# A change to a kernel

A Trainium2 kernel in raw Bass. Each change is traced through the code before it is run; then its result is given, and at the end why.

## The inputs

From the reference program:

~~~python
D_MODEL = 1024
BATCH = 1
SEQ = 256
DEPTH = 1
DEC_BATCH = 8
DEC_SEQ = 8
PAST_LEN = 2048
PAGE_SIZE = 128
MIX_WIDTH = D_MODEL
RET_WIDTH = MIX_WIDTH // 2
RET_HEADS = 4
RET_HEAD_DIM = RET_WIDTH // RET_HEADS
MLSTM_WIDTH = MIX_WIDTH - RET_WIDTH
MLSTM_HEADS = 4
MLSTM_HEAD_DIM = MLSTM_WIDTH // MLSTM_HEADS
CONV_WIDTH = 4
CHUNK = 128
ROPE_BASE = 10000.0
N_EXPERTS = 32
TOP_K = 4
D_FF = D_MODEL
SWIGLU_LIMIT = 7.0
SWIGLU_ALPHA = 1.702
EXPERT_BLOCK = 128
N_MOD = 6
EPS = 1e-6
PROJ_SIZES = (RET_WIDTH, RET_WIDTH, RET_WIDTH, RET_WIDTH, 2 * MLSTM_WIDTH, MLSTM_WIDTH, MLSTM_WIDTH, MLSTM_HEADS, MLSTM_HEADS)
PROJ_COLS = sum(PROJ_SIZES)
kernel_name = 'hybrid_retention_mlstm_moe_step'
_drawn_inputs = setup_inputs
def setup_inputs(seed: int = 0) -> dict:
    key = jax.random.key(seed)
    ks = iter(jax.random.split(key, 32))
    f32 = jnp.float32
    def nrm(shape, scale):
        return jax.random.normal(next(ks), shape, f32) * scale
    return {
        'x_prompt': nrm((BATCH, SEQ, D_MODEL), 1.0),
        'x_sample': nrm((DEC_BATCH, DEC_SEQ, D_MODEL), 1.0),
        'c_prompt': nrm((BATCH, D_MODEL), 1.0),
        'c_sample': nrm((DEC_BATCH, D_MODEL), 1.0),
        'state_ret': nrm((DEPTH, DEC_BATCH, RET_HEADS, RET_HEAD_DIM, RET_HEAD_DIM), 0.5),
        'state_mlstm_c': nrm((DEPTH, DEC_BATCH, MLSTM_HEADS, MLSTM_HEAD_DIM, MLSTM_HEAD_DIM), 0.5),
        'state_mlstm_n': nrm((DEPTH, DEC_BATCH, MLSTM_HEADS, MLSTM_HEAD_DIM), 0.5),
        'state_mlstm_m': nrm((DEPTH, DEC_BATCH, MLSTM_HEADS), 1.0),
        'state_conv': nrm((DEPTH, DEC_BATCH, CONV_WIDTH - 1, 2 * MLSTM_WIDTH), 1.0),
        'w_mod': nrm((DEPTH, D_MODEL, N_MOD * D_MODEL), 0.5 * D_MODEL ** -0.5),
        'b_mod': nrm((DEPTH, N_MOD * D_MODEL), 0.02),
        'g_mix': 1.0 + nrm((DEPTH, D_MODEL), 0.02),
        'g_ffn': 1.0 + nrm((DEPTH, D_MODEL), 0.02),
        'w_in': nrm((DEPTH, D_MODEL, PROJ_COLS), D_MODEL ** -0.5),
        'b_igate': nrm((DEPTH, MLSTM_HEADS), 0.1),
        'b_fgate': jnp.linspace(3.0, 6.0, MLSTM_HEADS, dtype=f32)[None, :] + nrm((DEPTH, MLSTM_HEADS), 0.1),
        'w_conv': nrm((DEPTH, CONV_WIDTH, 2 * MLSTM_WIDTH), CONV_WIDTH ** -0.5),
        'b_conv': nrm((DEPTH, 2 * MLSTM_WIDTH), 0.02),
        'g_ret': 1.0 + nrm((DEPTH, RET_HEADS, RET_HEAD_DIM), 0.02),
        'g_mlstm': 1.0 + nrm((DEPTH, MLSTM_HEADS, MLSTM_HEAD_DIM), 0.02),
        'w_out': nrm((DEPTH, MIX_WIDTH, D_MODEL), MIX_WIDTH ** -0.5),
        'w_router': nrm((DEPTH, D_MODEL, N_EXPERTS), D_MODEL ** -0.5),
        'b_router': nrm((DEPTH, N_EXPERTS), 0.01),
        'w_up': nrm((DEPTH, N_EXPERTS, D_MODEL, 2 * D_FF), D_MODEL ** -0.5),
        'b_up': nrm((DEPTH, N_EXPERTS, 2 * D_FF), 0.02),
        'w_down': nrm((DEPTH, N_EXPERTS, D_FF, D_MODEL), D_FF ** -0.5),
        'b_down': nrm((DEPTH, N_EXPERTS, D_MODEL), 0.02),
        'g_final': 1.0 + nrm((D_MODEL,), 0.02),
    }
def setup_inputs(seed=0):
    import zlib
    import numpy as np
    out = dict(_drawn_inputs(seed))
    spreads = {}
    factors = {'g_ffn': 3.414,
     'g_ret': 7.69,
     'g_mlstm': 8.0,
     'b_router': 5.831,
     'b_up': 8.0,
     'b_down': 33.583,
     'g_final': 9.349}
    for name, (base, spread) in spreads.items():
        noise = np.random.default_rng([zlib.crc32(name.encode()), seed]).standard_normal(out[name].shape)
        drawn = base * np.exp(spread * noise) if base else spread * noise
        out[name] = __import__('jax').numpy.asarray(drawn.astype(out[name].dtype))
    for name, factor in factors.items():
        out[name] = (out[name] * factor).astype(out[name].dtype)
    return out
~~~

## The kernel

This version passes the check below. Parts that the changes do not touch are left out, as marked.

~~~python
import numpy as np
import concourse.bass as bass
from concourse import mybir
from contextlib import ExitStack
D = 1024
KD = D // 128
SEQ, NSEQ, TS = 256, 8, 8
NTOK = SEQ + NSEQ * TS
NT = 3
ROWS = [128, 128, 64]
H = 4
HD = 128
NE = 32
# ... lines 14 to 16 left out
PAST = 2048
BIG_BLOCK = 128
SIZES = (32, 64, 128)
ROUNDS = -(-NTOK // BIG_BLOCK)
SLOT = 4096
def log_gamma():
    return np.log1p(-np.exp2(-5.0 - np.arange(H, dtype=np.float32))).astype(np.float32)
def constant_tables():
# ... lines 25 to 43 left out
    pos = np.stack([i, i + 128, PAST + i % TS], 1).astype(f)
# ... lines 45 to 47 left out
    t["sin"] = np.sin(ang).astype(f).reshape(128, NT * 64)
    idx = np.stack([i, i, i % TS], 1).astype(f)
    length = np.array([128, 128, TS], f)
# ... lines 51 to 57 stand in the diff
def gate_selectors():
    s = np.zeros((128, 4, NTOK), np.float32)
    cond = np.concatenate([np.zeros(SEQ, int), 1 + np.arange(NSEQ * TS) // TS])
# ... lines 61 to 63 left out
def build(nc, a):
    F32, BF, I32, U32 = mybir.dt.float32, mybir.dt.bfloat16, mybir.dt.int32, mybir.dt.uint32
    ALU, ACT, AX = mybir.AluOpType, mybir.ActivationFunctionType, mybir.AxisListType
    X = AX.X
    tabs = constant_tables()
# ... lines 69 to 75 stand in the diff
            n = int(np.prod(shape))
            assert off + n <= WORDS, (off, shape)
            v = mem[:, off:off + n]
            if len(shape) == 1:
                return v
            names = "abcd"[:len(shape)]
            return v.rearrange(f"p ({' '.join(names)}) -> p {' '.join(names)}",
                               **{k: s for k, s in zip(names, shape)})
        def at_bf(off, *shape):
            n = int(np.prod(shape))
            v = mem[:, off:off + n // 2].bitcast(BF)
            if len(shape) == 1:
                return v
            names = "abcd"[:len(shape)]
            return v.rearrange(f"p ({' '.join(names)}) -> p {' '.join(names)}",
                               **{k: s for k, s in zip(names, shape)})
# ... lines 92 to 94 left out
        def take(n):
            o = cursor[0]
            cursor[0] += n
            assert cursor[0] <= WORDS, cursor[0]
            return o
# ... lines 100 to 103 left out
        CW = cursor[0] - C0
        def K(name, *shape):
            v = tabs[name]
# ... lines 107 to 115 stand in the diff
              ("ipre", "fpre", "fabs", "b", "g", "M", "mt", "mprev", "wint", "expm", "wk", "btot", "mlast")}
        igf = at(take(16), 16)
        m0all = at(take(32), NSEQ, H)
# ... lines 119 to 129 stand in the diff
        take(33)
        hr = at(take(4), 4)
        mv2 = at(take(8), H, 2)
        top8 = at(take(24), NT, 8)
        idx8 = mem[:, cursor[0]:cursor[0] + 24].bitcast(U32).rearrange("p (t k) -> p t k", t=NT)
        take(24)
        idxf = at(take(24), NT, 8)
        nmax = at(take(4), 4)
        logit = at(take(96), NT, 32)
        pexp = at(take(96), NT, 32)
        ss = at(take(8), 8)
        halves = at(take(4), 4)
        rs = at(take(8), 8)
        B0 = cursor[0]
        o = B0
        hT = at(o, KD, NTOK)
# ... lines 146 to 156 stand in the diff
        acc = yfin; gateA = yfin; o += 3072
        mo = at(o, NT, 512); rg = at(o + 1536, NT, 512); xin = at(o, NT, D)
        h2p = at_bf(o, 3, NT, D); o += 3072
        rq = at(o, NT, 512); crow = at(o, D); o += 1536
        gateF = at(o, NT, D)
        gnorm = at(o, 2, 512)
        xpp = at(o, KD, 3 + SEQ); xps = at(o + KD * (3 + SEQ), KD, NSEQ, 3 + TS)
        o += KD * (3 + SEQ) + KD * NSEQ * (3 + TS)
        o5 = o
        qkT = at(o, KD, NTOK); o += KD * NTOK
# ... lines 167 to 177 stand in the diff
        assert o <= WORDS, o
        o = 4 * SLOT
        S0_near = at(o, 2, NSEQ, HD + 1); bmod = at(o, 12, 128); o += 2 * NSEQ * (HD + 1)
# ... lines 181 to 190 left out
        brows = at(4 * SLOT, 3 * D)
# ... lines 192 to 196 left out
        EARLY = 3
        SPLIT = [(0, 0), (1, 0), (0, 1), (2, 0), (1, 1), (0, 2), (2, 1), (1, 2), (2, 2)]
# ... lines 199 to 203 left out
        def S(name):
            if name not in sems:
                sems[name] = ctx.enter_context(nc.semaphore(name))
            return sems[name]
# ... lines 208 to 220 left out
        def flat(bank0, n):
            return psum[:, bank0:bank0 + -(-n // 512), :].rearrange("p b n -> p (b n)")[:, 0:n]
        def chained(eng, name):
            n = [0]
            def step(ins):
                n[0] += 1
                ins.then_inc(S(name), 1)
                eng.wait_ge(S(name), n[0])
# ... lines 229 to 263 left out
        def tok(t):
            return slice(128 * t, 128 * t + ROWS[t])
        block = ctx.enter_context(nc.Block())
        @block.sync
        def _(sp):
# ... lines 269 to 281 left out
            def load_state(i):
                src = a["state_mlstm_c"] if i >= H else a["state_ret"]
# ... lines 284 to 292 left out
            def expert_chunk(e, c):
                if c < 4:
                    src = a["w_up"][0][e, 256 * c:256 * (c + 1), :].rearrange("(j p) n -> p j n", p=128)
                    dst = at(c * SLOT, 2, 2 * D)
                else:
                    src = a["w_down"][0][e, 512 * (c - 4):512 * (c - 3), :].rearrange("(j p) n -> p j n", p=128)
                    dst = at(c * SLOT, 4, D)
# ... lines 300 to 327 left out
        def _(pe):
# ... lines 329 to 331 left out
            def take_chunk(n):
                pe.wait_ge(loaded[n % 4], 16 * (n // 4 + 1))
                return slot8(n % 4)
# ... lines 335 to 355 left out
            def cumulate():
                pe.wait_ge(S("logf_ready"), 1)
                for t in range(NT):
                    n = ROWS[t]
                    tri = K("tri") if t < 2 else K("triS")
# ... lines 361 to 396 left out
            for n in range(4, 20):
# ... lines 398 to 468 left out
                if name == "rv":
                    for h in range(2 * H):
                        src = (rq, rk)[h // H]
# ... lines 472 to 485 left out
            def scores(g):
                kind, t = GROUPS[g]
                n = ROWS[t]
                src = qkT if kind else rT
# ... lines 490 to 496 left out
            for g, (kind, t) in enumerate(GROUPS):
                n = ROWS[t]
                w = HD + kind
                src = qkT if kind else rT
# ... lines 501 to 553 left out
            pe.transpose(psum[0:4, 0, 128:256], Cst[:, 1, :, HD], ident).then_inc(S("n_rows"), 1)
            def turn_mixed(k, i):
                y = (rg, mo)[k // H]
                if i >= 6:
                    pe.wait_ge(S("evac2"), i - 5)
                for t in range(NT):
                    last = pe.transpose(psum[:, i % 6, tok(t)], y[0:ROWS[t], t, 128 * (k % H):128 * (k % H) + 128],
                                        ident[0:ROWS[t], 0:ROWS[t]])
# ... lines 562 to 573 stand in the diff
            pe.wait_ge(S("y_ready"), 5)
            pe.wait_ge(S("combined"), 6)
            pe.wait_ge(S("n_copied"), 1)
# ... lines 577 to 579 left out
            gate_rows(EARLY, 4)
            pe.wait_ge(S("y_ready"), 6)
# ... lines 582 to 642 stand in the diff
                    for k in range(KD):
                        for part in range(3):
# ... lines 645 to 734 left out
                        pe.wait_ge(S("added"), 3 * its + 2)
                    scatter(its, t)
# ... lines 737 to 742 stand in the diff
                expert(0, e, e, count, count_next)
            most = pe.value_load(counts_i[0:1, NE:NE + 1], min_val=0, max_val=NTOK)
# ... lines 745 to 753 left out
        def _(act):
            for dst, src in ((prow[0:4, :], a["w_conv"][0]), (prow[4:5, :], a["b_conv"]),
                             (prow[5:6, :], a["g_mix"]), (prow[6:7, :], a["g_ffn"]),
                             (prow[7:31, :], a["state_conv"][0].rearrange("b j n -> (b j) n"))):
                act.dma_start(dst, src).then_inc(S("params_in"), 16)
# ... lines 759 to 763 left out
            def evac(name, pairs):
# ... lines 765 to 767 left out
                act.copy(*pairs[-1]).then_inc(S("evacuated"), 1)
# ... lines 769 to 772 left out
            for t in range(4):
                src = a["b_mod"][0].rearrange("(n t j) -> t n j", t=4, j=128)[t]
                act.dma_start(bmod[32 * t:32 * t + 32, :, :], src.partition_broadcast(32)).then_inc(S("bmod_in"), 16)
            act.dma_start(wg[:, :, :], a["w_in"][0][:, 4096:4104].rearrange("(k p) n -> p k n", p=128)).then_inc(S("small_in"), 16)
            act.dma_start(igf[:, 0:4], a["b_igate"][0].partition_broadcast(128)).then_inc(S("small_in"), 16)
            act.dma_start(igf[:, 4:8], a["b_fgate"][0].partition_broadcast(128)).then_inc(S("small_in"), 16)
            act.dma_start(wr[:, :, :], a["w_router"][0].rearrange("(k p) n -> p k n", p=128)).then_inc(S("small_in"), 16)
            act.dma_start(brout, a["b_router"][0].partition_broadcast(128)).then_inc(S("small_in"), 16)
            act.dma_start(m0all[:, :, :], a["state_mlstm_m"][0].partition_broadcast(128)).then_inc(S("small_in"), 16)
            for b in range(NSEQ):
                act.dma_start(m0tok[TS * b:TS * b + TS, :], a["state_mlstm_m"][0][b].partition_broadcast(TS)).then_inc(S("small_in"), 16)
            def evac_mod(n):
                evac(f"mod{n}", [(modr[:, n, :], psum[:, bq(f"mod{n}"), 0:128])])
            def evac_modT(n):
                src = psum[:, bq(f"modT{n}"), 0:128].rearrange("p (t c) -> p t c", t=4)[:, :, 0:9]
# ... lines 788 to 819 left out
            for n in range(4, 20):
# ... lines 821 to 829 left out
                else:
                    for t in range(NT):
                        b = bq(f"{name}_{t}")
                        if name == "mv":
                            def dst(n_, c0, c1):
                                return vaug[0:n_, t, c0 // 128:c1 // 128, 0:128]
                        else:
                            def dst(n_, c0, c1):
                                return DST[name][0:n_, t, c0:c1]
                        if t < 2:
                            src = psum[:, b, :]
                            if name == "mv":
                                src = src.rearrange("p (h e) -> p h e", h=4)
                            evac(f"{name}_{t}", [(dst(128, 0, 512), src)])
                        else:
                            pairs = []
                            for u in range(2):
                                src = psum[64 * u:64 * u + 64, b, 0:256]
                                if name == "mv":
                                    src = src.rearrange("p (h e) -> p h e", h=2)
# ... lines 850 to 892 left out
            act.dma_start(a["m_s"][0], gt["mt"][TS - 1:64:TS, 2, :]).then_inc(S("state_out"), 16)
# ... lines 894 to 897 left out
            for i in range(2 * H):
                act.wait_ge(S("carriedS"), i + 1)
                dst = a["c_s"] if i >= H else a["ret_s"]
# ... lines 901 to 904 left out
            act.copy(tmpB[0:4, 1, :], psum[0:4, 0, 128:256]).then_inc(S("n_copied"), 1)
# ... lines 906 to 910 left out
            act.dma_start(sel.rearrange("p u t -> p (u t)"), a["selectors"]).then_inc(S("sel_in"), 16)
            act.dma_start(x2[:, 0:2, :], a["x_prompt"][0].rearrange("(t p) d -> p t d", p=128)).then_inc(S("x2_in"), 16)
            act.dma_start(x2[0:64, 2, :], a["x_sample"].rearrange("b t d -> (b t) d")).then_inc(S("x2_in"), 16)
            def evac2(i, dst, n, cols=512):
                act.wait_ge(S("proj2"), i + 1)
                act.copy(dst, psum[0:n, i % 6, 0:cols]).then_inc(S("evac2"), 1)
# ... lines 917 to 919 left out
            for t in range(NT):
                for u in range(2):
                    evac2(i, gateA[0:ROWS[t], t, 512 * u:512 * u + 512], ROWS[t])
                    i += 1
            act.wait_ge(S("y_ready"), len(GROUPS))
# ... lines 925 to 953 stand in the diff
                last = act.activation(pexp[0:n, t, :], logit[0:n, t, :], ACT.Exp, bias=nmax[0:n, t:t + 1])
            last.then_inc(S("softmax_exp"), 1)
            def copy_gathered(i, count):
                def copy(slots):
                    act.wait_ge(S("gathered"), i + 1)
                    act.copy(xg[:, :, 0:slots], flat(4, D).rearrange("p (k s) -> p k s", k=KD)[:, :, 0:slots])\
                       .then_inc(S("xg_ready"), 1)
                by_size(act, count, copy)
            def expert(r, e, it, count, count_next):
# ... lines 963 to 968 left out
                def turned(slots):
                    n = 8 * slots
                    act.wait_ge(S("act_turned"), it + 1)
                    act.copy(actT.rearrange("p j s -> p (j s)")[:, 0:n], flat(0, n)).then_inc(S("actT_ready"), 1)
# ... lines 973 to 977 left out
                act.copy(G, psum[:, 7, 0:NTOK]).then_inc(S("G_ready"), 1)
                act.wait_ge(used[4], it + 1)
# ... lines 980 to 988 stand in the diff
                expert(0, e, e, count, count_next)
            most = act.value_load(counts_i[0:1, NE:NE + 1], min_val=0, max_val=NTOK)
# ... lines 991 to 998 left out
            for t in range(NT):
                act.wait_ge(S("x3_ready"), t + 1)
                act.wait_ge(S("squares"), 6 + t)
                act.activation(gt_.rearrange("p u n -> p (u n)")[0:ROWS[t], :], x2[0:ROWS[t], t, :], ACT.Square,
                               accum_out=ss[0:ROWS[t], t:t + 1]).then_inc(S("squares"), 1)
            act.wait_ge(S("y_final"), 2)
            act.dma_start(a["y_prompt"][0].rearrange("(t p) d -> p t d", p=128), x2[:, 0:2, :]).then_inc(S("y_out"), 16)
            act.wait_ge(S("y_final"), 3)
            act.dma_start(a["y_sample"].rearrange("b t d -> (b t) d"), x2[0:64, 2, :]).then_inc(S("y_out"), 16)
# ... lines 1008 to 1011 left out
        def _(pool):
# ... lines 1013 to 1024 left out
            def rstd(out, src, scale):
                step(pool.tensor_scalar(out, src, scale, EPS, ALU.mult, ALU.add))
                return pool.tensor_tensor(out, out, halves[0:out.shape[0], 0:out.shape[1]], ALU.pow)
            def mod_bias(n):
                pool.wait_ge(S("evacuated"), Q[f"mod{n}"] + 1)
                pool.tensor_tensor(modr[:, n, :], modr[:, n, :], bmod[:, n, :], ALU.add).then_inc(S("mod_biased"), 1)
# ... lines 1031 to 1068 left out
            def mask_queries(i):
                q = (qkT if i >= H else rT)[:, i % H, SEQ:NTOK].rearrange("p (b t) -> p b t", b=NSEQ)
                pool.tensor_copy(QM[:, i % 2, :, 0:TS], q).then_inc(S("qmask_ready"), 1)
# ... lines 1072 to 1077 left out
            def head_rstd(g):
                pool.wait_ge(S("moments"), g + 1)
                n = ROWS[GROUPS[g][1]]
                rstd(hr[0:n, :], mv2[0:n, :, 1], 1.0).then_inc(S("head_rstd"), 1)
# ... lines 1082 to 1104 left out
            pool.wait_ge(S("y_ready"), len(GROUPS))
            pool.wait_ge(S("state_out"), 16 * STORES)
            pool.wait_ge(S("S0_out"), 16 * 2 * H)
# ... lines 1108 to 1131 stand in the diff
            def pick_bias(e):
                col = bass.ds(e, 1) if not isinstance(e, int) else slice(e, e + 1)
                pool.tensor_copy(bsel, K("biasrow")[:, col].to_broadcast([128, 128])).then_inc(S("bsel_ready"), 1)
# ... lines 1135 to 1137 left out
            pool.wait_ge(S("counts_ready"), 1)
# ... lines 1139 to 1145 left out
            for t in range(NT):
                pool.wait_ge(S("squares"), 7 + t)
                n = ROWS[t]
                rstd(rs[0:n, t:t + 1], ss[0:n, t:t + 1], 1.0 / D).then_inc(S("rstd3"), 1)
        @block.vector
        def _(dve):
            step = chained(dve, "dve_step")
            TT, TSC, STT = dve.tensor_tensor, dve.tensor_scalar, dve.scalar_tensor_tensor
            dve.wait_ge(S("rstd_ready"), 1)
# ... lines 1155 to 1157 left out
            def modulate(src, coef, n0, g_row, sem):
                step(STT(coef, modT[:, n0 + 8:n0 + 16, :], 1.0,
                         parT[:, :, g_row:g_row + 1].to_broadcast([128, KD, 9]), ALU.add, ALU.mult))
                for k in range(KD):
                    TSC(hT[:, k, 0:SEQ], src[:, k, 0:SEQ], coef[:, k, 0:1], modT[:, n0 + k, 0:1], ALU.mult, ALU.add)
                def seqs(v):
                    return v[:, :, SEQ:NTOK].rearrange("p k (b t) -> p k b t", b=NSEQ)
                def cols(v):
                    return v.unsqueeze(3).to_broadcast([128, KD, NSEQ, TS])
                step(TT(seqs(hT), seqs(src), cols(coef[:, :, 1:9]), ALU.mult))
                TT(seqs(hT), seqs(hT), cols(modT[:, n0:n0 + 8, 1:9]), ALU.add).then_inc(S(sem), 1)
# ... lines 1169 to 1374 left out
            for g in range(len(GROUPS)):
# ... lines 1376 to 1381 left out
                    carry(g + 1)
                norm_end(g)
                if samples:
# ... lines 1385 to 1463 stand in the diff
                    dve.wait_ge(S("gathered"), i)
                sl = K("slots")[:, bass.ds(r * 128, 128)] if not isinstance(r, int) else \
                    K("slots")[:, r * 128:r * 128 + 128]
# ... lines 1467 to 1470 left out
            def expert(r, e, it, count):
# ... lines 1472 to 1482 left out
                def swiglu(slots):
# ... lines 1484 to 1488 left out
                    TSC(g_, gate_in, 7.0, None, ALU.min).then_inc(S("gate_ready"), 1)
                    TSC(l_, lin_in, 7.0, -7.0, ALU.min, ALU.max).then_inc(S("lin_clipped"), 1)
                    dve.wait_ge(S("lin_clipped"), it + 1)
                    dve.wait_ge(S("gate_ready"), it + 1)
                    STT(l_, l_, 1.0, g_, ALU.add, ALU.mult).then_inc(S("lin_gated"), 1)
# ... lines 1494 to 1499 left out
            def add_scattered(it):
                for t in range(NT):
                    dve.wait_ge(S("scattered"), 3 * it + t + 1)
                    v = acc[:, t, :] if t < 2 else acc[:, 2, 0:512]
                    src = flat((6, 4, 6)[t], D if t < 2 else 512)
                    TT(v, v, src, ALU.add).then_inc(S("added"), 1)
                dve.wait_ge(S("added"), 3 * it + 4)
            def finish(its):
# ... lines 1508 to 1513 left out
                for t in range(NT):
                    n = ROWS[t]
                    dve.wait_ge(S("scattered"), 3 * its + t + 1)
                    if t < 2:
                        TT(acc[:, t, :], flat(6 - 2 * t, D), gateF[:, t, :], ALU.mult).then_inc(S("added"), 1)
                        dve.wait_ge(S("added"), 3 * its + 2 + t)
                    else:
                        for u in range(2):
                            cols = slice(512 * u, 512 * u + 512)
                            last = TT(acc[0:64, 2, cols], psum[64 * u:64 * u + 64, 6, :], gateF[0:64, 2, cols], ALU.mult)
# ... lines 1524 to 1530 stand in the diff
                step(TT(pexp[0:n, t, :], pexp[0:n, t, :], route[0:n, t, :], ALU.mult))
                step(dve.reduce_sum(nmax[0:n, t:t + 1], pexp[0:n, t, :], X))
                step(dve.reciprocal(nmax[0:n, t:t + 1], nmax[0:n, t:t + 1]))
                step(TSC(gate[0:n, t, 0:NE], pexp[0:n, t, :], nmax[0:n, t:t + 1], None, ALU.mult))
            for part in range(3):
                dve.wait_ge(S(f"part{part}"), NT)
# ... lines 1537 to 1579 left out
~~~

## The check

Each version is built for the chip and then run in the instruction-level simulator with its race detector on. The run must end, and the outputs must be finite and agree with the reference within bounds. A version can fail by a data race, a semaphore race, a deadlock, NaN or inf, wrong values, a read of memory that it has not written, or a refusal by the build. The simulator fills memory that was never written with NaN and refuses most reads of bytes that still belong to an earlier tile.

## Change 1, to the kernel above

~~~diff
--- before.py
+++ after.py
@@ -51,7 +51,7 @@
     t["qdec"] = np.exp(lg * (idx[:, :, None] + 1)).astype(f).reshape(128, NT * H)
     t["kdec"] = (np.exp(lg * (length[None, :, None] - 1 - idx[:, :, None])) * f(SCALE)).astype(f).reshape(128, NT * H)
     t["seqmask"] = ((i[:, None] // TS) == np.arange(NSEQ)[None, :]).astype(f)
-    t["slots"] = np.tile(np.arange(ROUNDS * 128, dtype=f), (128, 1))
+    t["slots"] = np.tile(np.arange(1, ROUNDS * 128 + 1, dtype=f), (128, 1))
     t["biasrow"] = ((i[:, None] % 32 == np.arange(33)[None, :] % NE) & (i[:, None] // 32 != 1)).astype(f)
     t["eidx"] = np.tile(np.arange(32, dtype=f), (128, 1))
     return {k: np.ascontiguousarray(v.astype(f)) for k, v in t.items()}
@@ -69,7 +69,7 @@
     lg = log_gamma()
     ctx = ExitStack()
     with ctx:
-        WORDS = 53110
+        WORDS = 53200
         mem = ctx.enter_context(nc.sbuf_tensor("mem", [128, WORDS], F32))
         psum = ctx.enter_context(nc.psum_tensor("psum", [128, 8, 512], F32))
         def at(off, *shape):
@@ -107,9 +107,13 @@
             return at(const_off[name], *(shape or (v.shape[1],)))
         ident = K("ident")
         ones = K("ones")
-        cT = at(take(KD * 32), KD, 32)
+        cT_off = take(KD * 32)
+        cT = at(cT_off, KD, 32)
+        P = at_bf(cT_off, NT, 128); bsel = at_bf(cT_off + 192, 128)
         parT = at(take(KD * 32), KD, 32)
-        coefA = at(take(KD * 9), KD, 9)
+        coefA_off = take(KD * 9)
+        coefA = at(coefA_off, KD, 9)
+        tri_bf = at_bf(coefA_off, 128)
         coefF = at(take(KD * 9), KD, 9)
         stat = at(take(160), 160)
         gt = {k: at(take(NT * H), NT, H) for k in
@@ -119,11 +123,13 @@
         m0tok = at(take(4), 4)
         cdec = at(take(64), 2, 32)
         nT = at(take(64), 2, 32)
-        wg = at(take(KD * 8), KD, 8)
+        wg_off = take(KD * 8)
+        wg = at(wg_off, KD, 8)
+        ones_bf = at_bf(wg_off, 128)
         wr = at(take(KD * NE), KD, NE)
         pos = at(take(NT * 33), NT, 33)
         gate = at(take(NT * 33), NT, 33)
-        route = at(take(NT * NE), NT, NE)
+        route = at_bf(take(NT * NE // 2), NT, NE)
         brout = at(take(NE), NE)
         counts = at(take(33), 33)
         counts_i = mem[:, cursor[0]:cursor[0] + 33].bitcast(I32)
@@ -146,11 +152,10 @@
         comb = at(o + 1024, H, HD + 1)
         nrm = at(o + 1540, H, 128)
         xg = at(o, KD, 128)
-        Pg = at(o + 1024, NT, 128); G = at(o + 1408, NTOK); P = at_bf(o + 1728, NT, 128)
-        bsel = at_bf(o + 1920, 128)
+        Pg = at(o + 1024, NT, 128); G = at(o + 1408, NTOK)
         o += KD * NTOK
         modr = at(o, 12, 128)
-        bparts = at_bf(o, 3 * D)
+        yd = at(o, 2, 512)
         o += 1536
         modT = at(o, 48, 9); o += 432
         rk = at(o, NT, 512); rv = at(o + 1536, NT, 512); yfin = at(o, NT, D); prow = at(o + 1536, D)
@@ -167,11 +172,11 @@
         rT = at(o, KD, NTOK); xnT = rT; o += KD * NTOK
         x2 = at(o5 + 296, NT, D)
         sel = at(o5 + 3368, 4, NTOK)
-        xnT2 = at(o5 + 4648, KD, NTOK); lgT = at(o5 + 4648, NTOK)
+        lgT = at(o5 + 4648, NTOK)
         gt_ = at(o5 + 3368, 2, 512); sg = at(o5 + 4392, 2, 512); li = at(o5 + 5416, 2, 512)
-        actT = at(o5 + 6440, KD, 128); yd = at(o5 + 7464, 2, 512)
+        actT = at(o5 + 6440, KD, 128); bparts = at_bf(o5 + 7464, 3 * D)
         gfin = li
-        assert o5 + 7464 + 1024 <= WORDS, o5 + 8488
+        assert o5 + 7464 + 1536 <= WORDS, o5 + 9000
         vaug = at(o, NT, H, HD + 1); o += NT * H * (HD + 1)
         Wm = at(o, NT, H, 128); o += 1536
         tmpA = at(o, H, 128); o += 512
@@ -562,12 +567,19 @@
                 last.then_inc(S("proj2"), 1)
             def gate_rows(i0, n0):
                 i = i0
+                late = i0 > EARLY
                 for t in range(NT):
                     for n in range(2):
-                        if i >= 6:
+                        if late:
+                            if i >= i0 + 2:
+                                pe.wait_ge(S("evac2"), i - 1)
+                            else:
+                                pe.wait_ge(S("residual"), 5 + i - i0)
+                        elif i >= 6:
                             pe.wait_ge(S("evac2"), i - 5)
+                        b = 6 + i % 2 if late else i % 6
                         for u in range(4):
-                            last = pe.matmul(psum[0:ROWS[t], i % 6, 128 * u:128 * u + 128], sel[:, u, tok(t)],
+                            last = pe.matmul(psum[0:ROWS[t], b, 128 * u:128 * u + 128], sel[:, u, tok(t)],
                                              modr[:, n0 + n, :], start=True, stop=True)
                         last.then_inc(S("proj2"), 1)
                         i += 1
@@ -582,61 +594,87 @@
             for k in range(EARLY, KD):
                 turn_mixed(k, k + 6)
             pe.wait_ge(S("evac2"), KD + 6)
-            for t in range(NT):
-                for u in range(2):
-                    i = 2 * t + u
-                    w = take_chunk(20 + u)
-                    if i >= 2:
-                        pe.wait_ge(S("residual"), i - 1)
-                    for k in range(KD):
-                        if t < 2:
-                            last = pe.matmul(psum[:, 6 + u, :], hT[:, k, tok(t)], w[:, k, :],
-                                             start=(k == 0), stop=(k == KD - 1))
-                            continue
-                        for v in range(2):
-                            last = pe.matmul(psum[64 * v:64 * v + 64, 6 + u, 0:256], hT[:, k, tok(t)],
-                                             w[:, k, 256 * v:256 * v + 256], start=(k == 0), stop=(k == KD - 1))
-                    last.then_inc(S("outproj"), 1)
+            def out_product(t, u):
+                i = 2 * t + u
+                w = take_chunk(20 + u)
+                if i >= 2:
+                    pe.wait_ge(S("residual"), i - 1)
+                for k in range(KD):
+                    if t < 2:
+                        last = pe.matmul(psum[:, 6 + u, :], hT[:, k, tok(t)], w[:, k, :],
+                                         start=(k == 0), stop=(k == KD - 1))
+                        continue
+                    for v in range(2):
+                        last = pe.matmul(psum[64 * v:64 * v + 64, 6 + u, 0:256], hT[:, k, tok(t)],
+                                         w[:, k, 256 * v:256 * v + 256], start=(k == 0), stop=(k == KD - 1))
+                last.then_inc(S("outproj"), 1)
+            def turn_normed(t):
+                n = ROWS[t]
+                pe.wait_ge(S("xn2_ready"), t + 1)
+                if t:
+                    pe.wait_ge(S("h2_ready"), t)
+                for k in range(KD):
+                    last = pe.transpose(flat(0, D)[:, 128 * k:128 * k + n], yfin[0:n, t, 128 * k:128 * k + 128],
+                                        ident[0:n, 0:n])
+                last.then_inc(S("xn2_turned"), 1)
+            def route_tile(t):
+                pe.wait_ge(S("h2_ready"), t + 1)
+                if t:
+                    pe.wait_ge(S("lgT_ready"), t)
+                for k in range(KD):
+                    last = pe.matmul(psum[0:32, 4, tok(t)], wr[:, k, :], hT[:, k, tok(t)],
+                                     start=(k == 0), stop=(k == KD - 1))
+                last.then_inc(S("routerT"), 1)
+            def turn_logits(t):
+                n = ROWS[t]
+                pe.wait_ge(S("lgT_ready"), t + 1)
+                if t:
+                    pe.wait_ge(S("logits_biased"), t)
+                pe.transpose(psum[0:n, 5, 32 * t:32 * t + 32], lgT[0:32, tok(t)], ident[0:32, 0:32])\
+                    .then_inc(S("logits"), 1)
+            def turn_rows(t):
+                pe.wait_ge(S("h2_ready"), t + 1)
+                if t:
+                    pe.wait_ge(S("part0"), t)
+                    pe.wait_ge(S("rest0"), t)
+                for k in range(KD):
+                    last = pe.transpose(flat(2, D)[0:ROWS[t], 128 * k:128 * k + 128], hT[:, k, tok(t)], ident)
+                last.then_inc(S("h2_rows"), 1)
+            def place_tile(t):
+                n = ROWS[t]
+                pe.wait_ge(S("route_ready"), t + 1)
+                pe.wait_ge(S("logits_biased"), NT)
+                for s in range(t):
+                    pe.matmul(psum[0:n, 5, 128 + 32 * t:160 + 32 * t], ones_bf[:, 0:n], route[:, s, :],
+                              start=(s == 0), stop=False)
+                pe.matmul(psum[0:n, 5, 128 + 32 * t:160 + 32 * t], tri_bf[0:n, 0:n], route[0:n, t, :],
+                          start=(t == 0), stop=True)
+                pe.matmul(psum[:, 0, 0:32], ones_bf[0:n, :], route[0:n, t, :], start=(t == 0),
+                          stop=(t == NT - 1)).then_inc(S("places"), 1)
+            out_product(0, 0)
+            out_product(0, 1)
+            out_product(1, 0)
+            turn_normed(0)
+            out_product(1, 1)
+            route_tile(0)
+            turn_rows(0)
+            out_product(2, 0)
+            turn_logits(0)
+            out_product(2, 1)
             pe.wait_ge(S("outproj"), 6)
             pe.nop().then_inc(used[0], 1)
             pe.nop().then_inc(used[1], 1)
+            turn_normed(1)
+            route_tile(1)
+            turn_normed(2)
+            turn_rows(1)
+            turn_logits(1)
+            route_tile(2)
+            turn_rows(2)
+            turn_logits(2)
+            for t in range(NT):
+                place_tile(t)
             gate_rows(KD + 6, 10)
-            pe.wait_ge(S("xn2_ready"), 3)
-            i = KD + 12
-            for k in range(KD):
-                pe.wait_ge(S("evac2"), i - 5)
-                for t in range(NT):
-                    last = pe.transpose(psum[:, i % 6, tok(t)], yfin[0:ROWS[t], t, 128 * k:128 * k + 128],
-                                        ident[0:ROWS[t], 0:ROWS[t]])
-                last.then_inc(S("proj2"), 1)
-                i += 1
-            pe.wait_ge(S("h2_ready"), 1)
-            for k in range(KD):
-                last = pe.matmul(psum[0:32, 6, 0:NTOK], wr[:, k, :], hT[:, k, :], start=(k == 0), stop=(k == KD - 1))
-            last.then_inc(S("routerT"), 1)
-            for t in range(NT):
-                pe.wait_ge(S("evac2"), KD * 2 + 12)
-                if t == 2:
-                    pe.wait_ge(S("rest0"), 1)
-                for k in range(KD):
-                    b = 2 * (t % 2) + k // 4
-                    last = pe.transpose(psum[0:ROWS[t], b, 128 * (k % 4):128 * (k % 4) + 128], hT[:, k, tok(t)], ident)
-                last.then_inc(S("h2_rows"), 1)
-            pe.wait_ge(S("lgT_ready"), 1)
-            for t in range(NT):
-                last = pe.transpose(psum[0:ROWS[t], 7, 32 * t:32 * t + 32], lgT[0:32, tok(t)], ident[0:32, 0:32])
-            last.then_inc(S("logits"), 1)
-            pe.wait_ge(S("route_ready"), 1)
-            for t in range(NT):
-                n = ROWS[t]
-                for s in range(t):
-                    pe.matmul(psum[0:n, 6, 32 * t:32 * t + 32], ones[:, 0:n], route[:, s, :], start=(s == 0), stop=False)
-                pe.matmul(psum[0:n, 6, 32 * t:32 * t + 32], K("tri")[0:n, 0:n], route[0:n, t, :],
-                          start=(t == 0), stop=True)
-            for s in range(NT):
-                last = pe.matmul(psum[:, 6, 96:128], ones[0:ROWS[s], :], route[0:ROWS[s], s, :], start=(s == 0),
-                                 stop=(s == NT - 1))
-            last.then_inc(S("places"), 1)
             def gather(i, count):
                 def products(slots):
                     pe.wait_ge(S("P_ready"), i + 1)
@@ -737,6 +775,7 @@
             for part in range(3):
                 pe.wait_ge(S(f"part{part}"), NT)
             gather(0, None)
+            pe.wait_ge(S("counts_ready"), 1)
             with pe.Fori(0, NE) as e:
                 count = pe.value_load(counts_i[0:1, bass.ds(e, 1)], min_val=0, max_val=NTOK)
                 count_next = pe.value_load(counts_i[0:1, bass.ds(e + 1, 1)], min_val=0, max_val=NTOK)
@@ -925,29 +964,44 @@
             for k in range(EARLY, KD):
                 evac2(i, hT[:, k, :], 128, NTOK)
                 i += 1
-            for t in range(NT):
+            def square_tile(t):
                 act.wait_ge(S("residual"), 2 * t + 2)
                 act.wait_ge(S("squares"), 3 + t)
-                act.activation(yd.rearrange("p u n -> p (u n)")[0:ROWS[t], :], x2[0:ROWS[t], t, :], ACT.Square,
+                act.activation(li.rearrange("p u n -> p (u n)")[0:ROWS[t], :], x2[0:ROWS[t], t, :], ACT.Square,
                                accum_out=ss[0:ROWS[t], 3 + t:4 + t]).then_inc(S("squares"), 1)
-            for t in range(NT):
-                for u in range(2):
-                    evac2(i, gateF[0:ROWS[t], t, 512 * u:512 * u + 512], ROWS[t])
-                    i += 1
-            for k in range(KD):
-                evac2(i, xnT2[:, k, :], 128, NTOK)
-                i += 1
-            act.wait_ge(S("routerT"), 1)
-            act.copy(lgT[0:32, :], psum[0:32, 6, 0:NTOK]).then_inc(S("lgT_ready"), 1)
-            for t, part in SPLIT:
+            def copy_logits(t):
+                act.wait_ge(S("routerT"), t + 1)
+                act.copy(lgT[0:32, tok(t)], psum[0:32, 4, tok(t)]).then_inc(S("lgT_ready"), 1)
+            def take_part(t, part):
                 n = ROWS[t]
                 if part == 0:
                     act.wait_ge(S("h2_rows"), t + 1)
-                    src = flat(2 * (t % 2), D)[0:n]
+                    src = flat(2, D)[0:n]
                 else:
                     act.wait_ge(S(f"rest{part - 1}"), t + 1)
                     src = yfin[0:n, t, :]
                 act.copy(h2p[0:n, part, t, :], src).then_inc(S(f"part{part}"), 1)
+            square_tile(0)
+            square_tile(1)
+            copy_logits(0)
+            take_part(0, 0)
+            take_part(0, 1)
+            square_tile(2)
+            take_part(0, 2)
+            copy_logits(1)
+            take_part(1, 0)
+            copy_logits(2)
+            take_part(2, 0)
+            take_part(1, 1)
+            take_part(1, 2)
+            take_part(2, 1)
+            take_part(2, 2)
+            for t in range(NT):
+                for u in range(2):
+                    act.wait_ge(S("proj2"), i + 1)
+                    act.copy(gateF[0:ROWS[t], t, 512 * u:512 * u + 512], psum[0:ROWS[t], 6 + i % 2, :])\
+                        .then_inc(S("evac2"), 1)
+                    i += 1
             act.wait_ge(S("softmax_in"), 1)
             for t in range(NT):
                 n = ROWS[t]
@@ -980,9 +1034,11 @@
                 act.wait_ge(used[5], it + 1)
                 act.copy(yd.rearrange("p u n -> p (u n)"), flat(2, D)).then_inc(S("y_copied"), 1)
             act.wait_ge(S("P_zero"), 1)
+            act.wait_ge(S("yd_zero"), 1)
             act.nop().then_inc(S("G_ready"), 1)
             act.nop().then_inc(S("y_copied"), 1)
             copy_gathered(0, None)
+            act.wait_ge(S("counts_ready"), 1)
             with act.Fori(0, NE) as e:
                 count = act.value_load(counts_i[0:1, bass.ds(e, 1)], min_val=0, max_val=NTOK)
                 count_next = act.value_load(counts_i[0:1, bass.ds(e + 1, 1)], min_val=0, max_val=NTOK)
@@ -1108,24 +1164,27 @@
             for q in range(4):
                 pool.dma_start(brows[32 * q:32 * q + 32, 0:2 * D], a["b_up"][0]).then_inc(S("brows_in"), 16)
                 pool.dma_start(brows[32 * q:32 * q + 32, 2 * D:3 * D], a["b_down"][0]).then_inc(S("brows_in"), 16)
-            pool.wait_ge(S("squares"), 6)
-            rstd(rs[:, 0:3], ss[:, 3:6], 1.0 / D).then_inc(S("rstd_ready"), 1)
-            pool.wait_ge(S("residual"), 6)
-            pool.wait_ge(S("rstd_ready"), 2)
             step(pool.memset(h2p[64:128, :, 2, :], 0.0))
+            pool.memset(P, 0.0)
+            pool.tensor_copy(tri_bf, K("tri"))
+            pool.tensor_copy(ones_bf, ones).then_inc(S("P_zero"), 1)
             pool.wait_ge(S("brows_in"), 16 * 8)
-            pool.wait_ge(S("proj2"), KD + 12)
             step(pool.tensor_copy(bparts, brows))
             step(pool.tensor_tensor(brows[64:128, :], brows[64:128, :], bparts[64:128, :], ALU.subtract))
+            step(pool.tensor_copy(bparts[64:128, :], brows[64:128, :]))
+            for t in range(NT):
+                pool.wait_ge(S("squares"), 4 + t)
+                n = ROWS[t]
+                rstd(rs[0:n, t:t + 1], ss[0:n, 3 + t:4 + t], 1.0 / D).then_inc(S("rstd_ready"), 1)
+                pool.wait_ge(S("rstd_ready"), 2 + t)
+                if t == 0:
+                    step(pool.tensor_tensor(brows[96:128, :], brows[96:128, :], bparts[96:128, :], ALU.subtract))
+                    pool.tensor_copy(bparts[96:128, :], brows[96:128, :]).then_inc(S("bias_split"), 1)
+                    pool.wait_ge(S("bias_split"), 1)
             pool.wait_ge(S("h2_rows"), NT)
             pool.memset(G, 0.0)
-            pool.memset(yd, 0.0)
-            pool.memset(P, 0.0).then_inc(S("P_zero"), 1)
-            pool.wait_ge(S("P_zero"), 1)
-            step(pool.tensor_copy(bparts[64:128, :], brows[64:128, :]))
-            step(pool.tensor_tensor(brows[96:128, :], brows[96:128, :], bparts[96:128, :], ALU.subtract))
-            pool.tensor_copy(bparts[96:128, :], brows[96:128, :]).then_inc(S("bias_split"), 1)
-            pool.wait_ge(S("bias_split"), 1)
+            pool.wait_ge(S("proj2"), KD + 12)
+            pool.memset(yd, 0.0).then_inc(S("yd_zero"), 1)
             def expert(r, e, it):
                 pool.wait_ge(used[4], it + 1)
                 pick_bias(e + 1)
@@ -1385,79 +1444,100 @@
                     carry(g + 1)
                 if more:
                     combine(g + 1)
+            step(STT(coefF, modT[:, 32:40, :], 1.0, parT[:, :, 6:7].to_broadcast([128, KD, 9]), ALU.add, ALU.mult))
+            step(dve.memset(pos, 0.0))
             dve.wait_ge(S("x2_in"), 32)
             dve.wait_ge(S("evac2"), KD + 6)
-            for t in range(NT):
-                n = ROWS[t]
-                for u in range(2):
-                    i = 2 * t + u
-                    dve.wait_ge(S("outproj"), i + 1)
-                    xs = x2[0:n, t, 512 * u:512 * u + 512]
-                    ga = gateA[0:n, t, 512 * u:512 * u + 512]
-                    if t < 2:
-                        step(TT(ga, psum[0:n, 6 + u, :], ga, ALU.mult))
-                    else:
-                        for v in range(2):
-                            gv = ga[:, 256 * v:256 * v + 256]
-                            last = TT(gv, psum[64 * v:64 * v + 64, 6 + u, 0:256], gv, ALU.mult)
-                        step(last)
-                    TT(xs, xs, ga, ALU.add).then_inc(S("residual"), 1)
-            dve.wait_ge(S("rstd_ready"), 2)
-            for t in range(NT):
+            def residual(t, u):
+                n = ROWS[t]
+                dve.wait_ge(S("outproj"), 2 * t + u + 1)
+                xs = x2[0:n, t, 512 * u:512 * u + 512]
+                ga = gateA[0:n, t, 512 * u:512 * u + 512]
+                if t < 2:
+                    step(TT(ga, psum[0:n, 6 + u, :], ga, ALU.mult))
+                else:
+                    for v in range(2):
+                        gv = ga[:, 256 * v:256 * v + 256]
+                        last = TT(gv, psum[64 * v:64 * v + 64, 6 + u, 0:256], gv, ALU.mult)
+                    step(last)
+                TT(xs, xs, ga, ALU.add).then_inc(S("residual"), 1)
+            def normalise(t):
+                dve.wait_ge(S("rstd_ready"), 2 + t)
                 TSC(yfin[0:ROWS[t], t, :], x2[0:ROWS[t], t, :], rs[0:ROWS[t], t:t + 1], None, ALU.mult)\
                     .then_inc(S("xn2_ready"), 1)
-            dve.wait_ge(S("evac2"), 2 * KD + 12)
-            modulate(xnT2, coefF, 24, 6, "h2_ready")
+            def modulate_tile(t):
+                dve.wait_ge(S("xn2_turned"), t + 1)
+                src = flat(0, D).rearrange("p (k s) -> p k s", k=KD)
+                if t < 2:
+                    for k in range(KD):
+                        last = TSC(hT[:, k, tok(t)], src[:, k, :], coefF[:, k, 0:1], modT[:, 24 + k, 0:1],
+                                   ALU.mult, ALU.add)
+                    last.then_inc(S("h2_ready"), 1)
+                    return
+                def seqs(v):
+                    return v.rearrange("p k (b t) -> p k b t", b=NSEQ)
+                def cols(v):
+                    return v.unsqueeze(3).to_broadcast([128, KD, NSEQ, TS])
+                dst = seqs(hT[:, :, SEQ:NTOK])
+                step(TT(dst, seqs(src[:, :, 0:64]), cols(coefF[:, :, 1:9]), ALU.mult))
+                TT(dst, dst, cols(modT[:, 24:32, 1:9]), ALU.add).then_inc(S("h2_ready"), 1)
             def leave_rest(t, part):
                 n = ROWS[t]
                 dve.wait_ge(S(f"part{part}"), t + 1)
                 rest = yfin[0:n, t, :]
-                before = rest if part else flat(2 * (t % 2), D)[0:n]
+                before = rest if part else flat(2, D)[0:n]
                 TT(rest, before, h2p[0:n, part, t, :], ALU.subtract).then_inc(S(f"rest{part}"), 1)
-            leave_rest(0, 0)
-            leave_rest(1, 0)
-            leave_rest(0, 1)
-            dve.wait_ge(S("logits"), 1)
-            for t in range(NT):
-                n = ROWS[t]
-                TT(logit[0:n, t, :], psum[0:n, 7, 32 * t:32 * t + 32], brout[0:n, :], ALU.add)\
+            def choose(t):
+                n = ROWS[t]
+                dve.wait_ge(S("logits"), t + 1)
+                TT(logit[0:n, t, :], psum[0:n, 5, 32 * t:32 * t + 32], brout[0:n, :], ALU.add)\
                     .then_inc(S("logits_biased"), 1)
-            leave_rest(2, 0)
-            dve.wait_ge(S("logits_biased"), NT)
-            for t in range(NT):
-                last = dve.max(top8[0:ROWS[t], t, :], logit[0:ROWS[t], t, :])
-            step(last)
-            for t in range(NT):
-                dve.max_index(idx8[0:ROWS[t], t, :], top8[0:ROWS[t], t, :], logit[0:ROWS[t], t, :])
-                last = TSC(nmax[0:ROWS[t], t:t + 1], top8[0:ROWS[t], t, 0:1], -1.0, None, ALU.mult)
-            last.then_inc(S("softmax_in"), 1)
-            dve.wait_ge(S("softmax_in"), 1)
-            for t in range(NT):
-                last = dve.tensor_copy(idxf[0:ROWS[t], t, :], idx8[0:ROWS[t], t, :])
-            step(last)
-            for k in range(4):
-                for t in range(NT):
-                    n = ROWS[t]
+                dve.wait_ge(S("logits_biased"), t + 1)
+                step(dve.max(top8[0:n, t, :], logit[0:n, t, :]))
+                dve.max_index(idx8[0:n, t, :], top8[0:n, t, :], logit[0:n, t, :])
+                last = TSC(nmax[0:n, t:t + 1], top8[0:n, t, 0:1], -1.0, None, ALU.mult)
+                if t == NT - 1:
+                    last.then_inc(S("softmax_in"), 1)
+                    dve.wait_ge(S("softmax_in"), 1)
+                else:
+                    step(last)
+                step(dve.tensor_copy(idxf[0:n, t, :], idx8[0:n, t, :]))
+                for k in range(4):
                     if k == 0:
                         last = TSC(route[0:n, t, :], K("eidx")[0:n, :], idxf[0:n, t, 0:1], None, ALU.is_equal)
                     else:
                         last = STT(route[0:n, t, :], K("eidx")[0:n, :], idxf[0:n, t, k:k + 1], route[0:n, t, :],
                                    ALU.is_equal, ALU.add)
-                if k < 3:
-                    step(last)
-            last.then_inc(S("route_ready"), 1)
-            leave_rest(1, 1)
-            leave_rest(2, 1)
-            step(dve.memset(pos, 0.0))
-            dve.wait_ge(S("places"), 1)
+                    if k < 3:
+                        step(last)
+                last.then_inc(S("route_ready"), 1)
+            def locate(t):
+                n = ROWS[t]
+                return TT(pos[0:n, t, 0:NE], psum[0:n, 5, 128 + 32 * t:160 + 32 * t], route[0:n, t, :], ALU.mult)
+            residual(0, 0)
+            residual(0, 1)
+            normalise(0)
+            residual(1, 0)
+            modulate_tile(0)
+            residual(1, 1)
+            normalise(1)
+            leave_rest(0, 0)
+            residual(2, 0)
+            leave_rest(0, 1)
+            residual(2, 1)
+            modulate_tile(1)
+            normalise(2)
+            choose(0)
+            modulate_tile(2)
+            leave_rest(1, 0)
+            choose(1)
+            leave_rest(2, 0)
+            choose(2)
+            dve.wait_ge(S("route_ready"), NT)
+            dve.wait_ge(S("places"), NT)
             for t in range(NT):
-                n = ROWS[t]
-                last = TT(pos[0:n, t, 0:NE], psum[0:n, 6, 32 * t:32 * t + 32], route[0:n, t, :], ALU.mult)
+                last = locate(t)
             step(last)
-            step(TSC(pos, pos, -1.0, None, ALU.add))
-            step(dve.tensor_copy(counts[:, 0:NE], psum[:, 6, 96:128]))
-            step(dve.reduce_max(counts[:, NE:NE + 1], counts[:, 0:NE], X))
-            dve.tensor_copy(counts_i, counts).then_inc(S("counts_ready"), 1)
             dve.wait_ge(S("P_zero"), 1)
             def one_hot(r, e, i):
                 if not isinstance(i, int) or i > 0:
@@ -1524,7 +1604,11 @@
                         finish_step(last)
                     TT(x2[0:n, t, :], x2[0:n, t, :], acc[0:n, t, :], ALU.add).then_inc(S("x3_ready"), 1)
             one_hot(0, 0, 0)
-            dve.wait_ge(S("route_ready"), 1)
+            leave_rest(1, 1)
+            leave_rest(2, 1)
+            step(dve.tensor_copy(counts[:, 0:NE], psum[:, 0, 0:32]))
+            step(dve.reduce_max(counts[:, NE:NE + 1], counts[:, 0:NE], X))
+            dve.tensor_copy(counts_i, counts).then_inc(S("counts_ready"), 1)
             dve.wait_ge(S("softmax_exp"), 1)
             for t in range(NT):
                 n = ROWS[t]
~~~

### Trace

1. The hunks in order.
- Tables: `slots` now holds 1..384.
- `WORDS` goes from 53110 to 53200.
- `P` and `bsel` move onto `cT`, `tri_bf` onto `coefA`, `ones_bf` onto `wg`; `route` becomes bf16.
- `yd` moves onto `modr`, `bparts` to `o5 + 7464`; `xnT2` goes.
- PE: late `gate_rows` uses banks 6/7. Output product, turns, router, row turns and places are interleaved per tile over banks 0 to 7. A `counts_ready` wait is added.
- ACT: squares land in `li`; the order is per tile; it waits on `yd_zero` and `counts_ready`.
- Pool: memsets and bias split move earlier, with one rstd per tile.
- DVE: per-tile helpers, `coefF` computed early, the -1 on `pos` removed, counts taken after `one_hot`.

2. Space. `mem` is 53200*4 = 212800 bytes per partition. The Trainium skill's SBUF page gives 224 KiB less 16 KiB of scratch, about 208 KiB, which this nearly fills. `route` takes 48 words for 96 bf16. `P` is 192 words and `bsel` 64, exactly the 256 of `cT`. `tri_bf` is 64 of 72 words, `ones_bf` 64 of 64. `bparts` is 1536 words, 7464..9000, starting where `actT` ends. The assertion needs `o5 <= 44200`; the constants that fix `o5` are left out, so this sum cannot be formed.

3. Slot numbering. Are unrouted tokens excluded? `locate` multiplies an inclusive count by `route`, so a routed token has 1, 2, ... and an unrouted one 0. Rows 64..127 of tile 2 and column 32 stay 0 from `step(dve.memset(pos, 0.0))`. Slots start at 1, so 0 never matches; round r covers 128r+1..128r+128. This is the old comparison shifted by one on both sides.

4. Early `pool.memset(h2p[64:128, :, 2, :])` now may run while PE still does `turn_mixed` from `mo` and `rg`. Do they overlap? `h2p` part p, tile 2 is words (3p+2)*512: 1024..1536, 2560..3072, 4096..4608. Those are tile 2 of `mo`, tile 2 of `rg`, tile 2 of `rq`. `turn_mixed` reads `y[0:ROWS[t], t, ...]`, so only rows 0..63 there. The memset takes rows 64..127. Disjoint.

5. Reused small buffers. `P`, `tri_bf`, `ones_bf` are written after Pool's `y_ready` 6 wait, long after `cT`, `coefA`, `wg` served modulation and gates; the exact reads are left out. Does PE see `tri_bf` written? `place_tile` has no `P_zero` wait, but `turn_normed` needs `xn2_ready`, from `normalise`, which needs `rstd_ready` 2+t, issued by Pool after that copy with chained waits between. Each Q7 core serves the queue in order, and an instruction completes when all eight are done, so the later completion covers the earlier. Operands are bf16 against bf16, with values 0 and 1 exact.

6. `bparts` at 7464..9000 covers old `Wm` (6668..8204) and `tmpA` (8204..8716). Pool first waits for `y_ready` 6, every `state_out` and `S0_out`, so the group work is over. `li` (5416..6440) covers `vaug`; ACT writes it after `residual` 2, which follows PE's group matmuls. The bias split keeps its sequence: copy, subtract on 64.., copy, subtract on 96.., copy, each chained.

7. `yd` on `modr`. `gate_rows(3, 4)` takes i = 3..8, `turn_mixed` 9..13, late `gate_rows(14, 10)` 14..19, so `proj2` ends at 20. Pool waits `proj2` KD+12 = 20 before `memset(yd)`. `G` is zeroed before it, after `h2_rows` 3, when PE has finished with `hT`; ACT waits `yd_zero` before `G_ready` and `y_copied`.

8. Late gate banks. i=14 uses bank 6 and waits `residual` 5, the read of (2,0); i=15 uses bank 7 and waits `residual` 6. i=16 waits `evac2` 15, the evacuation of i=14; i=19 waits 18, that of i=17. ACT reads `6 + i % 2` from the same i=14. Matched.

9. Tile banks. `turn_normed(0)` writes banks 0, 1 after `evac2` 14; later ones wait `h2_ready` t, DVE's read. Router bank 4 waits `lgT_ready` t. Bank 5 logits wait `logits_biased` t. Banks 2, 3 wait `part0` and `rest0` t, covering both readers, and DVE's read itself waits for ACT's. Places in bank 5 wait `logits_biased` 3. Bank 0 counts begin after `route_tile(2)` needed `h2_ready` 3.

10. Accumulation bits. Counts in bank 0 start at t=0 and run to t=2; between them only bank 5 matmuls are issued, so no other `start` clears bank 0. For t=2 in bank 5: s=0 starts, s=1 and the `tri_bf` product add. For t=0 the triangle product alone starts. Sound by the PSUM page's zero-region rule.

11. `hT` is overwritten tile by tile. `modulate_tile(0)` waits `xn2_turned` 1, behind `out_product(0, *)`; (1,1) and tile 2 read other columns. Tiles 1 and 2 wait `xn2_turned` 2 and 3, after all six products. `coefF` is the old expression with n0=24. Its `modT` columns 32..39 come from ACT evacuations, and the new line stands before `evac2` 14. The ordering wait would be in group code left out; DVE has by then consumed the last projections, so nothing printed shows a gap.

12. Deadlock walk. PE (1,0) needs residual 1; turn 0 needs `normalise(0)`, from square 0 at residual 2. DVE `normalise(1)` needs square 1 at residual 4, just done. `leave_rest(0,0)` needs ACT `copy_logits(0)` and `take_part(0,0)`, from PE `route_tile(0)` and `turn_rows(0)`, both issued before (2,0). `leave_rest(0,1)` needs `take_part(0,1)`, before `square_tile(2)`. `residual(2,1)` then frees square 2. PE turn 1 frees `modulate_tile(1)`; turn 2 follows `normalise(2)`. `choose(0)` has its logits already. PE `turn_rows(1)` has `rest0` 1; `leave_rest(1,0)` frees `turn_rows(2)`; `choose(1)` frees `turn_logits(2)`; then `choose(2)`. No cycle.

13. The end. ACT `take_part(1,2)` and `(2,2)` need `rest1` 2 and 3, which DVE makes after `one_hot(0,0,0)`, needing only `P_zero` and places. DVE posts `counts_ready` before waiting for `softmax_exp`, and ACT proceeds through gate copies to Exp without waiting for it. Can an expert overwrite bank 0 before the counts copy? PE's `gather(0)` precedes the new `counts_ready` wait and its output is banks 4, 5 by ACT's `flat(4, D)`; expert work comes after the wait. `locate` has read bank 5 before `one_hot` lets `P_ready` rise.

14. Per-tile `choose`: max, then max_index and negation, then step, cast, four compares chained. `softmax_in` rises only at tile 2, after the chained earlier tiles, so `nmax` is complete for ACT.

15. Every printed access closes. The riskiest is the early `h2p` memset beside `turn_mixed`, closed by `y[0:ROWS[t], t, ...]`. What remains open is the unseen `o5` total and the unseen wait behind early `coefF`. The forecast is a pass.

Verdict before the run: it passes the check (chance of passing: 82 in 100).

### Result

The version passed the check. It also gave the right result on a Trainium2 chip.

## Why change 1 passed

A near version failed with a data race:

~~~text
PsumBankConflict: PSUM bank conflict (core 0): PE WRITE(psum) and the earlier DVE READ(psum) both use PSUM bank 5, partitions 0-31, and nothing orders them: the earlier instruction is DVE instruction #354 and engine PE is only synchronized with DVE instructions through #353.
Prior Instruction I-3932 : DVE TensorTensor wait:S[logits]>=1 out=[dt.float32@mem_set+29073:[[53200, 128], [1, 32]]] in=[dt.float32@psum_set+2560:[[4096, 128], [1, 32]], dt.float32@mem_set+28887:[[53200, 128], [1, 32]]] op=AluOpType.add  update:S[dve_step]++1
[cut]
~~~

From that version to this one (the hunks that bear on the fault; 4 others are left out):

~~~diff
--- before.py
+++ after.py
@@ -625,4 +629,6 @@
                 n = ROWS[t]
                 pe.wait_ge(S("lgT_ready"), t + 1)
+                if t:
+                    pe.wait_ge(S("logits_biased"), t)
                 pe.transpose(psum[0:n, 5, 32 * t:32 * t + 32], lgT[0:32, tok(t)], ident[0:32, 0:32])\
                     .then_inc(S("logits"), 1)
@@ -638,4 +644,5 @@
                 n = ROWS[t]
                 pe.wait_ge(S("route_ready"), t + 1)
+                pe.wait_ge(S("logits_biased"), NT)
                 for s in range(t):
                     pe.matmul(psum[0:n, 5, 128 + 32 * t:160 + 32 * t], ones_bf[:, 0:n], route[:, s, :],
@@ -1484,5 +1491,7 @@
                 n = ROWS[t]
                 dve.wait_ge(S("logits"), t + 1)
-                step(TT(logit[0:n, t, :], psum[0:n, 5, 32 * t:32 * t + 32], brout[0:n, :], ALU.add))
+                TT(logit[0:n, t, :], psum[0:n, 5, 32 * t:32 * t + 32], brout[0:n, :], ALU.add)\
+                    .then_inc(S("logits_biased"), 1)
+                dve.wait_ge(S("logits_biased"), t + 1)
                 step(dve.max(top8[0:n, t, :], logit[0:n, t, :]))
                 dve.max_index(idx8[0:n, t, :], top8[0:n, t, :], logit[0:n, t, :])
@@ -1505,6 +1514,4 @@
             def locate(t):
                 n = ROWS[t]
-                dve.wait_ge(S("places"), t + 1)
-                dve.wait_ge(S("route_ready"), t + 1)
                 return TT(pos[0:n, t, 0:NE], psum[0:n, 5, 128 + 32 * t:160 + 32 * t], route[0:n, t, :], ALU.mult)
             residual(0, 0)
@@ -1527,4 +1534,6 @@
             leave_rest(2, 0)
             choose(2)
+            dve.wait_ge(S("route_ready"), NT)
+            dve.wait_ge(S("places"), NT)
             for t in range(NT):
                 last = locate(t)
~~~

The easiest place to break is PSUM bank 5. It holds the three logit tiles at `32 * t` and the three place tiles at `128 + 32 * t`, so PE writes new columns while DVE may still be reading older ones in the same bank. The Trainium skill's PSUM page says the columns do not matter: two engines on one bank and 32-partition quadrant collide.

In this version `choose` raises `logits_biased` on the add that reads bank 5. `turn_logits` waits for `logits_biased` t, and `place_tile` waits for `logits_biased` NT before its first write. DVE waits for `places` NT before any `locate`, so PE has finished writing bank 5 by then.

The near version used `step(TT(logit...))`, which raises only `dve_step`. Its message shows that instruction: DVE #354, reading bank 5 at offset 2560, with `update:S[dve_step]++1`. PE was ordered only through #353. The PE instruction is cut from the message; it is likely the transpose of `turn_logits(1)`, which then waited for `lgT_ready` alone. Its `locate(0)` also waited only for `places` 1, leaving `place_tile(1)` free to write bank 5 beside that read (not run separately).

The trace in hindsight. The forecast was right. Step 9 decided it: bank 5 logits wait `logits_biased` t and places wait for 3, which is what the near version lacked. Step 13 covers the `locate` reads only in part; `dve.wait_ge(S("places"), NT)` orders them after the last PE write. Steps 2, 5 and 11 rested partly on left-out lines: the value of `o5`, the last reads of `cT`, `coefA` and `wg`, and the ordering before the early `coefF`. The pass settles that the allocation fits and that the simulator found no unordered access there. Step 15 called the `h2p` memset riskiest; the near run shows that bank 5 was where a version really broke.

To carry over. When a batched PSUM stage is split into tiles that share one bank and 32-partition quadrant, check that before its next write there, even to other columns, the other engine waits for a semaphore that shows each read there complete, for example one raised on the read or on a later compute instruction of the reading engine.
